# A change to a kernel

A Trainium2 kernel in Tile. Each change is traced through the code before it is run; then its result is given, and at the end why.

## The inputs

From the reference program:

~~~python
D_MODEL = 1024
BATCH = 1
SEQ = 512
DEPTH = 1
DEC_BATCH = 8
DEC_SEQ = 4
PAST_LEN = 256
PAGE_SIZE = 128
D_CONV = 512
CONV_WIDTH = 3
N_HEADS = 8
HEAD_DIM = 64
D_ATTN = N_HEADS * HEAD_DIM
Q_BLOCK = 128
N_GROUPS = 4
EXPERTS_PER_GROUP = 4
N_EXPERTS = N_GROUPS * EXPERTS_PER_GROUP
TOP_K = 2
D_EXPERT = 512
LN_EPS = 1e-5
DEEPNORM_ALPHA = (2 * DEPTH) ** 0.25
DEEPNORM_BETA = (8 * DEPTH) ** -0.25
N_IN = 3 * D_CONV + 3 * D_ATTN + N_HEADS + 2 * D_MODEL
SPLIT_POINTS = (D_CONV, 2 * D_CONV, 3 * D_CONV,
                3 * D_CONV + D_ATTN, 3 * D_CONV + 2 * D_ATTN, 3 * D_CONV + 3 * D_ATTN,
                3 * D_CONV + 3 * D_ATTN + N_HEADS, 3 * D_CONV + 3 * D_ATTN + N_HEADS + D_MODEL)
kernel_name = 'hybrid_conv_fox_hmoe_decode_step'
_drawn_inputs = setup_inputs
def setup_inputs(seed: int = 0) -> dict:
    key = jax.random.key(seed)
    ks = jax.random.split(key, 24)
    n_pages = PAST_LEN // PAGE_SIZE
    n_used = DEC_BATCH * n_pages
    n_pool = n_used + (n_used + 3) // 4
    f32 = jnp.float32
    nrm = lambda k, shape, s: jax.random.normal(k, shape, f32) * s
    page_table = jax.random.permutation(ks[0], n_pool)[:n_used].reshape(DEC_BATCH, n_pages).astype(jnp.int32)
    return {
        'x_prompt': nrm(ks[1], (BATCH, SEQ, D_MODEL), 1.0),
        'x_sample': nrm(ks[2], (DEC_BATCH, DEC_SEQ, D_MODEL), 1.0),
        'cache_k': nrm(ks[3], (DEPTH, n_pool, PAGE_SIZE, N_HEADS, HEAD_DIM), 1.0),
        'cache_v': nrm(ks[4], (DEPTH, n_pool, PAGE_SIZE, N_HEADS, HEAD_DIM), 1.0),
        'cache_logf': jax.nn.log_sigmoid(3.0 + nrm(ks[5], (DEPTH, n_pool, PAGE_SIZE, N_HEADS), 1.0)),
        'state_conv': nrm(ks[6], (DEPTH, DEC_BATCH, CONV_WIDTH - 1, D_CONV), 0.5),
        'page_table': page_table,
        'w_in': nrm(ks[7], (DEPTH, D_MODEL, N_IN), D_MODEL ** -0.5),
        'b_f': 3.0 + nrm(ks[8], (DEPTH, N_HEADS), 0.5),
        'conv_w': nrm(ks[9], (DEPTH, CONV_WIDTH, D_CONV), 0.5),
        'w_conv_out': nrm(ks[10], (DEPTH, D_CONV, D_MODEL), D_CONV ** -0.5),
        'w_attn_out': nrm(ks[11], (DEPTH, D_ATTN, D_MODEL), D_ATTN ** -0.5),
        'w_o': nrm(ks[12], (DEPTH, D_MODEL, D_MODEL), DEEPNORM_BETA * D_MODEL ** -0.5),
        'ln1_g': 1.0 + nrm(ks[13], (DEPTH, D_MODEL), 0.05),
        'ln1_b': nrm(ks[14], (DEPTH, D_MODEL), 0.02),
        'w_group': nrm(ks[15], (DEPTH, D_MODEL, N_GROUPS), D_MODEL ** -0.5),
        'w_router': nrm(ks[16], (DEPTH, D_MODEL, N_EXPERTS), D_MODEL ** -0.5),
        'w1': nrm(ks[17], (DEPTH, N_EXPERTS, D_MODEL, D_EXPERT), D_MODEL ** -0.5),
        'w3': nrm(ks[18], (DEPTH, N_EXPERTS, D_MODEL, D_EXPERT), D_MODEL ** -0.5),
        'w2': nrm(ks[19], (DEPTH, N_EXPERTS, D_EXPERT, D_MODEL), DEEPNORM_BETA * D_EXPERT ** -0.5),
        'ln2_g': 1.0 + nrm(ks[20], (DEPTH, D_MODEL), 0.05),
        'ln2_b': nrm(ks[21], (DEPTH, D_MODEL), 0.02),
    }
def setup_inputs(seed=0):
    import zlib
    import numpy as np
    out = dict(_drawn_inputs(seed))
    spreads = {}
    factors = {'cache_logf': 4.753, 'ln2_b': 2.755}
    for name, (base, spread) in spreads.items():
        noise = np.random.default_rng([zlib.crc32(name.encode()), seed]).standard_normal(out[name].shape)
        drawn = base * np.exp(spread * noise) if base else spread * noise
        out[name] = __import__('jax').numpy.asarray(drawn.astype(out[name].dtype))
    for name, factor in factors.items():
        out[name] = (out[name] * factor).astype(out[name].dtype)
    return out
~~~

## The kernel

This version passes the check below. Parts that the changes do not touch are left out, as marked.

~~~python
from contextlib import ExitStack
import concourse.bass as bass
import concourse.tile as tile
from concourse import mybir
from concourse._compat import with_exitstack
from concourse.masks import make_identity
import concourse._compat as _compat
def _quiet(msg, *args, **kwargs):
    kwargs.pop("level", None)
_compat.warn_once_per_call_stack = _quiet
_compat.log.warn_once_per_call_stack = _quiet
F32 = mybir.dt.float32
F32R = mybir.dt.float32r
BF = mybir.dt.bfloat16
I32 = mybir.dt.int32
AF = mybir.ActivationFunctionType
ALU = mybir.AluOpType
AX = mybir.AxisListType.X
PSUM = bass.MemoryType.PSUM
D = 1024
NPR = 512
NSM = 32
T = NPR + NSM
HT = T // 2
NT = 5
NH = 8
HD = 64
PG = 128
NE = 16
NG = 4
EG = 4
NR = NG + NE
DE = 512
EPS = 1e-5
ALPHA = 2.0 ** 0.25
CAP = 128
BIG = 1.0e30
FAR = 8192.0
NRB = 7
AHEAD = 5
THR0 = 16
YB = 3
NXG = 3
VW = 260
LATE = tuple(range(NRB + 6, NRB + 11))
C_XC, C_BG, C_CG, C_Q, C_K, C_V, C_FG, C_GA, C_GB = 0, 512, 1024, 1536, 2048, 2560, 3072, 3080, 4104
@with_exitstack
def layer_kernel(ctx: ExitStack, tc: tile.TileContext, i_, o_):
    nc = tc.nc
    mm = nc.tensor.matmul
    x_p = i_["x_prompt"].rearrange("a s d -> (a s) d")
    x_s = i_["x_sample"].rearrange("a s d -> (a s) d")
# ... lines 53 to 77 left out
    cs_o = o_[9].rearrange("l a r c -> (l a r) c")
    def rows_of(t):
        return 128 if t < 4 else NSM
    x1d = tc.dram_tile([T, D], F32, name="x1d")
    acc = tc.dram_tile([T, D], F32, name="acc")
    cdr = tc.dram_tile([NH, NPR], F32, name="cdr")
    const = ctx.enter_context(tc.tile_pool(name="const", bufs=1))
    base_p = ctx.enter_context(tc.tile_pool(name="basep", bufs=1))
    psum = ctx.enter_context(tc.tile_pool(name="psum", bufs=1, space=PSUM))
    ph1 = ExitStack()
    p1 = ph1.enter_context(tc.tile_pool(name="p1", bufs=1))
    def big(name, shape, dt=F32):
        return base_p.tile(shape, dt, name=name, tag="big", bufs=3)
    def ps_mm(name):
        return psum.tile([128, 2, 512], F32, name=name, tag="mm", bufs=2)
    def ps_s(name):
        return psum.tile([128, 512], F32, name=name, tag="s", bufs=2)
    def ps_t(name):
        return psum.tile([128, 4, 128], F32, name=name, tag="t", bufs=1)
    def ps_o(name):
        return psum.tile([128, 4, 128], F32, name=name, tag="o", bufs=1)
    def split(src, shape, name, eng=None):
        h = base_p.tile(shape, F32R, name=name + "h", tag="wh", bufs=4)
        l = base_p.tile(shape, F32R, name=name + "l", tag="wl", bufs=4)
        nc.scalar.activation(h, src, AF.Copy)
        (eng or nc.vector).tensor_sub(l, src, h.bitcast(F32))
        return h, l
    def mm3(out, ah, al, bh, bl, first, last):
        mm(out, al, bh, start=first, stop=False)
        mm(out, ah, bl, start=False, stop=False)
        mm(out, ah, bh, start=False, stop=last)
    ident = const.tile([128, 128], F32, name="ident")
    make_identity(nc, ident)
    def f8(name, dt=F32, shape=None):
        return p1.tile(shape or [128, 4, T], dt, name=name, tag="f8", bufs=5)
    def raw_tile(name, w=256):
        return base_p.tile([128, 8, w], F32, name=name, tag="raw", bufs=2)
    def raw_in(c0, name, w=256):
        r = raw_tile(name, w)
        nc.sync.dma_start(r, w_in[:, :, c0:c0 + w])
        return r
    xa = [f8(f"xa{a}", shape=[128, 2, D]) for a in range(3)]
    def x_in(t):
        n = rows_of(t)
        nc.sync.dma_start(xa[t // 2][:n, t % 2], x_p[t * 128:(t + 1) * 128, :] if t < 4 else x_s)
    x_in(0)
    rv = [raw_tile("wv0", VW)]
# ... lines 125 to 130 left out
    bfb = p1.tile([128, NH], F32, name="bfb")
    nc.gpsimd.dma_start(bfb, i_["b_f"].to_broadcast([128, NH]))
    cw = p1.tile([128, 3, 4], F32, name="cw")
    nc.gpsimd.dma_start(cw, i_["conv_w"].rearrange("l j (f p) -> p (l j) f", p=128),
                        allow_slow_non_contiguous=True)
    st_sb = p1.tile([16, 512], F32, name="st_sb", tag="stsb")
    nc.gpsimd.dma_start(st_sb, st_rows)
    ptb = p1.tile([128, 16], I32, name="ptb")
    nc.gpsimd.dma_start(ptb, ptab.rearrange("n j -> (n j)").unsqueeze(0).to_broadcast([128, 16]))
    pt16 = p1.tile([16, 1], I32, name="pt16")
    for j in range(2):
        nc.gpsimd.dma_start(pt16[8 * j:8 * j + 8, :], ptab[:, j:j + 1])
    wrr = const.tile([128, 8, NR], F32, name="wrr")
    nc.gpsimd.dma_start(wrr[:, :, :NG], w_g)
    nc.gpsimd.dma_start(wrr[:, :, NG:], w_r)
    gb = const.tile([128, 2, 8], F32, name="gb")
# ... lines 147 to 151 left out
    def x_feat(t):
        n = rows_of(t)
        cs = slice(t * 128, t * 128 + n)
        pm = ps_mm("xT").rearrange("p a (k c) -> p (a k) c", k=4)
        for k in range(8):
            nc.tensor.transpose(pm[:, k, :n], xa[t // 2][:n, t % 2, k * 128:(k + 1) * 128], ident[:n, :n])
        nc.scalar.activation(xth[:, :, cs], pm[:, :, :n], AF.Copy)
        nc.vector.tensor_sub(xtl[:, :, cs], pm[:, :, :n], xth[:, :, cs].bitcast(F32))
        if t == NT - 1:
            nc.vector.tensor_copy(smp, pm[:, :, :n])
    smp = const.tile([128, 8, NSM], F32, name="smp")
    sel = const.tile([128, NSM], F32, name="sel")
    halves = [(0, slice(0, HT)), (1, slice(HT, T))]
    def sample_rows(name, w_of, n, part):
        pm = ps_mm(name)
        for i in range(2):
            for c in range(4):
                k = 2 * c + i
                mm(pm[32 * c:32 * c + 32, 0, :n], smp[:, k], w_of(k), start=i == 0, stop=i == 1,
                   skip_group_check=True)
        nc.scalar.activation(part[:, :n], pm[:, 0, :n], AF.Copy)
        mm(pm[:NSM, 1, :n], sel, part[:, :n], start=True, stop=True)
        return pm[:NSM, 1, :n]
    v = p1.tile([128, NT, 512], F32, name="v")
    zf = p1.tile([128, NT, NH], F32, name="zf")
# ... lines 177 to 179 left out
    for un in range(2):
        hl = [split(rv[un][:, a:min(a + 3, 8)], [128, min(3, 8 - a), VW], "wv") for a in (0, 3, 6)]
        def w_of(k):
            return hl[k // 3][0][:, k % 3], hl[k // 3][1][:, k % 3]
        for t in (range(NT) if un == 0 else (4, 0, 1, 2, 3)):
            n = rows_of(t)
            if un == 0 and t + 1 < NT:
                x_feat(t + 1)
            if t < 4:
                pm = ps_mm("pv")
                ts = slice(t * 128, t * 128 + n)
                for k in range(8):
                    mm3(pm[:n, 0, :VW], xth[:, k, ts], xtl[:, k, ts], *w_of(k), k == 0, k == 7)
                pv = pm[:n, 0, :VW]
            else:
                part = p1.tile([128, VW], F32, name="vpart", tag="at_t", bufs=2)
                pv = sample_rows("pvs", lambda k: rv[un][:, k], VW, part)
            if un == 0:
                nc.scalar.activation(v[:n, t, :VW], pv, AF.Copy)
            else:
                nc.scalar.activation(v[:n, t, VW:], pv[:, :512 - VW], AF.Copy)
                nc.vector.tensor_add(zf[:n, t], pv[:, 512 - VW:], bfb[:n])
    nc.gpsimd.dma_start(vp_o.rearrange("(t p) c -> p t c", p=128), v[:, :4])
    nc.gpsimd.dma_start(vs_o, v[:NSM, 4])
    zz = zf.rearrange("p t h -> p (t h)")
    lft = p1.tile([128, NT, NH], F32, name="lft")
    def fs(name):
        return p1.tile([128, NT * NH], F32, name=name)
    az, ez, u, lu = fs("az"), fs("ez"), fs("uz"), fs("lu")
    nc.scalar.activation(az, zz, AF.Abs)
    nc.scalar.activation(ez, az, AF.Exp, scale=-1.0)
# ... lines 211 to 220 left out
    identb = const.tile([128, 128], BF, name="identb")
    nc.vector.tensor_copy(identb, ident)
    ones = p1.tile([128, 288], F32, name="ones")
    nc.gpsimd.memset(ones, 1.0)
    upto = p1.tile([128, 128], F32, name="upto")
    nc.gpsimd.affine_select(upto, ones[:, :128], pattern=[[1, 128]], compare_op=ALU.is_ge, fill=0.0,
                            base=0, channel_multiplier=-1)
    upto4 = p1.tile([NSM, NSM], F32, name="upto4")
# ... lines 229 to 231 left out
    cmask = p1.tile([128, 128], BF, name="cmask")
# ... lines 233 to 235 left out
    later = p1.tile([128, 128], F32, name="later")
    nc.gpsimd.affine_select(later, ones[:, :128], pattern=[[-1, 128]], compare_op=ALU.is_gt, fill=0.0,
                            base=0, channel_multiplier=1)
    before = const.tile([128, 128], BF, name="before")
    nc.gpsimd.affine_select(before, ones[:, :128], pattern=[[1, 128]], compare_op=ALU.is_gt, fill=0.0,
                            base=0, channel_multiplier=-1)
    onesb = const.tile([128, 128], BF, name="onesb")
    nc.gpsimd.memset(onesb, 1.0)
    rsel = p1.tile([NH, 4, NH, 4], F32, name="rsel")
# ... lines 245 to 247 left out
    prow = const.tile([128, 1], I32, name="prow")
    nc.gpsimd.iota(prow, pattern=[[0, 1]], base=0, channel_multiplier=1)
    pcol = const.tile([128, 1], F32, name="pcol")
    nc.vector.tensor_copy(pcol, prow)
    slot = const.tile([128, 128], BF, name="slot")
    nc.gpsimd.iota(slot, pattern=[[1, 128]], base=1, channel_multiplier=0,
                   allow_small_or_imprecise_dtypes=True)
    if CAP < 128:
        nc.vector.memset(slot[:, CAP:], -5.0)
    rn = p1.tile([128, 2], F32, name="rn")
    rni = p1.tile([128, 2], I32, name="rni")
# ... lines 259 to 261 left out
    coln = p1.tile([128, 2, 8, 4], F32, name="coln", tag="trc", bufs=2)
# ... lines 263 to 266 left out
    smask = p1.tile([128, 2, 32], BF, name="smask")
    for g in range(2):
        a = p1.tile([128, 32], F32, name="sma", tag="tra", bufs=2)
        b = p1.tile([128, 32], F32, name="smb", tag="trb", bufs=2)
# ... lines 271 to 276 left out
    pgi = p1.tile([128, 16], I32, name="pgi")
    nc.vector.tensor_scalar(pgi, ptb, float(PG), pcol, op0=ALU.mult, op1=ALU.add)
    pages = big("pages", [128, 8, 512])
    def page(rows, x, slot_):
        nc.gpsimd.indirect_dma_start(out=pages[:, slot_], out_offset=None, in_=rows,
                                     in_offset=bass.IndirectOffsetOnAxis(ap=pgi[:, x:x + 1], axis=0))
    for x in range(8):
        page(ck_rows, x, x)
    def proj_steps(wh, wl, box, name="pj"):
        pm = ps_mm(name)
        for hf, cs in halves:
            for k in range(8):
                mm3(pm[:, hf, :HT], wh[:, k], wl[:, k], xth[:, k, cs], xtl[:, k, cs], k == 0, k == 7)
                if k == 3:
                    yield
            if hf == 0:
                yield
        box.append(pm[:, :, :HT])
    def proj(wh, wl):
        box = []
        for _ in proj_steps(wh, wl, box):
            pass
        return box[0]
    def h2(ap):
        return ap.rearrange("p (a b) -> p a b", a=2)
    def cols(raw, c, name):
        return split(raw[:, :, c * 128:(c + 1) * 128], [128, 8, 128], name)
    qT, kT = f8("qT"), f8("kT")
    def qk_steps(un):
        raws = [raw_in(c0 + 256 * un, "wqk") for c0 in (C_Q, C_K)]
        for c in range(2):
            for dst, raw, sc in ((qT, raws[0], HD ** -0.5), (kT, raws[1], 1.0)):
                box = []
                yield from proj_steps(*cols(raw, c, "wqk"), box)
                nc.scalar.activation(h2(dst[:, 2 * un + c]), box[0], AF.Copy, scale=sc)
                yield
    stT = p1.tile([128, 4, 16], F32, name="stT")
    ych, ycl = f8("ych", F32R), f8("ycl", F32R)
    ctl = p1.tile([128, 4, 2 + 16], F32, name="ctl")
    def conv_steps():
        for un in range(2):
# ... lines 318 to 321 left out
            for c in range(2):
# ... lines 323 to 325 left out
                cg = p1.tile([128, T], F32, name="cg", tag="tra", bufs=2)
# ... lines 327 to 331 left out
                U = p1.tile([128, 2 + NPR + 48], F32, name="U", tag="trb", bufs=2)
# ... lines 333 to 339 left out
                V = p1.tile([128, T], F32, name="V", tag="trc", bufs=2)
# ... lines 341 to 353 left out
            for c in range(2):
# ... lines 355 to 357 left out
                V = vs[c]
# ... lines 359 to 362 left out
    def run(gen, n=10 ** 9):
        for _ in range(n):
            if next(gen, run) is run:
                return
# ... lines 367 to 375 left out
    cq = p1.tile([128, 4, NH], F32, name="cq")
    nc.vector.tensor_copy(cq.rearrange("p t h -> p (t h)"), cpv[:, :32])
    esb = p1.tile([NH, NSM], F32, name="esb")
# ... lines 379 to 382 left out
    nege = p1.tile([NH, NSM], F32, name="nege")
# ... lines 384 to 392 left out
    cc = p1.tile([NH, NPR], F32, name="cc", tag="stsb")
# ... lines 394 to 396 left out
    def later_steps():
        yield from qk_steps(1)
        yield from conv_steps()
    rest = later_steps()
    OT = f8("OT")
    ckbs = {}
    def scores(pr, i):
        if i == 0:
            ckbs[pr] = p1.tile([128, 2, NPR], F32, name="ckb", tag="ckb", bufs=2)
# ... lines 406 to 408 left out
        nm = p1.tile([128, 3, 2], F32, name="nm", tag="nm", bufs=4)
        out = []
        for hh in range(2):
            rs = slice(64 * hh, 64 * hh + 64)
            S = ps_s("S")
# ... lines 414 to 419 left out
            tt = p1.tile([128, 512], F32, name="at_t", tag="at_t", bufs=2)
# ... lines 421 to 423 left out
            pp = p1.tile([128, 512], F32, name="at_p", tag="at_p", bufs=4)
# ... lines 425 to 428 left out
        for hh in range(2):
            nc.vector.tensor_scalar(out[hh][:, :n], out[hh][:, :n], nm[:, 2, hh:hh + 1], None, op0=ALU.mult)
        return out
    def weights_t(i, pp):
        ptp = ps_mm("ptp")
        for hh in range(2):
            for j in range(i + 1):
                nc.tensor.transpose(ptp[:, hh, j * 128:(j + 1) * 128], pp[hh][:, j * 128:(j + 1) * 128], ident)
        pt = p1.tile([128, 2, 512], F32, name="at_pt", tag="at_pt", bufs=2)
        n = 128 * (i + 1)
        nc.scalar.activation(pt[:, :, :n], ptp[:, :, :n], AF.Copy)
        return pt
    def values(pr, i, pt):
        po = (ps_t if i % 2 else ps_o)("po")[:, 0]
        for j in range(i + 1):
            for hh in range(2):
                h = 2 * pr + hh
                mm(po[64 * hh:64 * hh + 64], v[:, j, h * HD:(h + 1) * HD], pt[:, hh, j * 128:(j + 1) * 128],
                   start=j == 0, stop=j == i, skip_group_check=True)
        nc.scalar.activation(OT[:, pr, i * 128:(i + 1) * 128], po, AF.Copy)
    jobs = [(pr, i) for pr in range(4) for i in range(4)]
    pp = scores(*jobs[0])
    for x, (pr, i) in enumerate(jobs):
        if x == 13:
            lg = p1.tile([16, PG, NH], F32, name="lg", tag="ckb", bufs=2)
# ... lines 454 to 465 left out
    lt = p1.tile([128, 16, NH], F32, name="lt", tag="lt")
# ... lines 467 to 473 left out
    dd = p1.tile([128, 2, 64], F32, name="dd", tag="dd")
    nc.vector.tensor_copy(dd, dps[:, 0].rearrange("p (a b) -> p a b", a=2))
    for g in range(2):
        tg = NPR + 16 * g
        qbd = p1.tile([128, 4, 4, 32], F32, name="qbd", tag="at_t", bufs=2)
# ... lines 479 to 485 left out
        eqr = p1.tile([NH, 4, NH, 4], F32, name="eqr", tag="eqr")
# ... lines 487 to 490 left out
        dde = p1.tile([128, 2, 32, 4], F32, name="dde", tag="dde")
# ... lines 492 to 494 left out
        S = ps_s("Ss")
# ... lines 496 to 503 left out
        for x in range(8):
# ... lines 505 to 509 left out
            kt = p1.tile([128, 4, 128], F32, name="kt", tag="at_pt", bufs=2)
# ... lines 511 to 516 left out
        nm = p1.tile([128, 3], F32, name="nms", tag="nm", bufs=4)
        nc.vector.tensor_reduce(nm[:, 0:1], S[:, :288], axis=AX, op=ALU.max, negate=True)
        pp = p1.tile([128, 288], F32, name="sp", tag="at_t", bufs=2)
# ... lines 520 to 526 left out
        pt = p1.tile([128, 3, 128], F32, name="spt", tag="at_pt", bufs=2)
# ... lines 528 to 530 left out
        po = ps_o("spo").rearrange("p a b -> p (a b)")
# ... lines 532 to 539 left out
        so = p1.tile([128, 512], F32, name="so", tag="at_p", bufs=4)
# ... lines 541 to 553 left out
    for t in range(NT):
# ... lines 555 to 558 left out
        ko = p1.tile([128, 4, 128], F32, name="ko", tag="at_pt", bufs=2)
# ... lines 560 to 567 left out
    cpo = p1.tile([2, 512], F32, name="cpo", tag="tra", bufs=2)
# ... lines 569 to 573 left out
    cso = p1.tile([16, 512], F32, name="cso", tag="tra", bufs=2)
    nc.vector.tensor_copy(cso, cps[:16].rearrange("p a b -> p (a b)"))
    nc.gpsimd.dma_start(cs_o, cso)
    def raw_4k(src, name, tag="raw"):
        r = base_p.tile([128, 4, 512], F32, name=name, tag=tag, bufs=2)
        nc.sync.dma_start(r, src)
        return r
    mix = big("mix", [128, 8, T])
    def branch(w_out, c_gate, sh, sl, first):
        for un in range(4):
# ... lines 584 to 587 left out
            for c in range(2):
# ... lines 589 to 591 left out
                e = p1.tile([128, T], F32, name="sg", tag="tra", bufs=2)
# ... lines 593 to 603 left out
                else:
                    nc.vector.tensor_mul(h2(e), h2(e), py[:, :, :HT])
                    nc.vector.tensor_add(mix[:, f], mix[:, f], e)
    branch(w_co, C_GA, ych, ycl, True)
    oth, otl = f8("oth", F32R), f8("otl", F32R)
    for f in range(4):
        nc.scalar.activation(oth[:, f], OT[:, f], AF.Copy)
        nc.vector.tensor_sub(otl[:, f], OT[:, f], oth[:, f].bitcast(F32))
    branch(w_ao, C_GB, oth, otl, False)
    mxh, mxl = big("mxh", [128, 8, T], F32R), big("mxl", [128, 8, T], F32R)
    for f in range(8):
        nc.scalar.activation(mxh[:, f], mix[:, f], AF.Copy)
        nc.vector.tensor_sub(mxl[:, f], mix[:, f], mxh[:, f].bitcast(F32))
    nc.vector.tensor_copy(smp, mix[:, :, NPR:])
    ph1.close()
    raw_o = [raw_4k(w_o[:, 4 * a:4 * a + 4, n * 512:(n + 1) * 512], "wo") for n in range(2) for a in range(2)]
    p2 = ctx.enter_context(tc.tile_pool(name="p2", bufs=1))
    rbig = big("rbig", [128, 4, D])
    xgs = []
    for b in range(NXG):
        xgs.append(p2.tile([128, D], F32, name=f"xg{b}"))
# ... lines 625 to 627 left out
    for t in range(4):
        nc.sync.dma_start(res[t], x_p[t * 128:(t + 1) * 128, :])
    x_load = nc.sync.dma_start(rsm[:NSM], x_s)
    def lnw(i, w):
        for a, nm_ in enumerate((f"ln{i}_g", f"ln{i}_b")):
            nc.sync.dma_start(w[a], i_[nm_].to_broadcast([128, D]))
        return w
    wr3 = p2.tile([128, 2, 8, 32], F32, name="wr3", tag="xgh", bufs=1)
# ... lines 636 to 640 left out
    def small(name, shape, dt=F32):
        return p2.tile([128] + shape, dt, name=name)
    def bc(ap, k):
        return ap.unsqueeze(len(ap.shape)).to_broadcast(list(ap.shape) + [k])
    order = (4, 0, 1, 2, 3)
# ... lines 646 to 654 left out
    stt = p2.tile([128, NT, 2, 6], F32, name="stt")
    mvs = p2.tile([128, NT, 5], F32, name="mvs")
    def ln_stats(z, n, t, a):
        nc.vector.bn_stats(stt[:n, t, a], z[:n, a * 512:(a + 1) * 512])
    def ln_scale(n, t, eps=EPS):
        m = mvs[:n, t]
        nc.vector.bn_aggr(m[:, 0:2], stt[:n, t])
        nc.vector.tensor_scalar(m[:, 2:3], m[:, 1:2], eps, None, op0=ALU.add)
        nc.scalar.activation(m[:, 2:3], m[:, 2:3], AF.Sqrt)
        nc.vector.reciprocal(m[:, 3:4], m[:, 2:3])
        return m
    def refine(m):
        v, r, q = m[:, 1:2], m[:, 3:4], m[:, 4:5]
        nc.vector.scalar_tensor_tensor(q, v, EPS / ALPHA ** 2, r, op0=ALU.add, op1=ALU.mult)
        nc.vector.scalar_tensor_tensor(q, q, -0.5, r, op0=ALU.mult, op1=ALU.mult)
        nc.vector.scalar_tensor_tensor(r, q, 1.5, r, op0=ALU.add, op1=ALU.mult)
    warm = p2.tile([128, 1], F32, name="warm")
    nc.vector.memset(warm, 1.0)
    def warm_sqrt():
        nc.scalar.activation(warm, warm, AF.Sqrt)
# ... lines 675 to 679 left out
    lpart = p2.tile([128, NT, 128], F32, name="lpart", tag="xgl", bufs=1)
# ... lines 681 to 684 left out
    def parts_of(x, n, cm=None):
# ... lines 686 to 690 left out
        zT = p2.tile([128, 4, 128], F32, name="zT", tag=("hh", "hl")[x % 2], bufs=1)
# ... lines 692 to 705 left out
        dv = p2.tile([128, 5, 4, 4], F32, name="dv", tag="dv", bufs=2)
# ... lines 707 to 719 left out
    def ln1_out(x):
# ... lines 721 to 723 left out
        x1 = p2.tile([128, D], F32, name="x1", tag="y", bufs=YB)
# ... lines 725 to 733 left out
        def start_acc():
            nc.sync.dma_start(acc[t * 128:t * 128 + m, :], x1[:m])
# ... lines 736 to 738 left out
    for n in range(2):
        cs = slice(n * 512, (n + 1) * 512)
        hl = []
# ... lines 742 to 745 left out
        for x, t in enumerate(order):
            if (n, x) == (0, 3):
                ones2 = p2.tile([128, 128], F32, name="ones2", tag="soh", bufs=2)
                nc.gpsimd.memset(ones2, 1.0)
                wsum = p2.tile([128, 2, 32], F32, name="wsum", tag="dv", bufs=2)
# ... lines 751 to 753 left out
                nc.vector.tensor_copy(cb.rearrange("p a j -> p (a j)"), pcb[:, :64])
            m = rows_of(t)
            if t < 4:
                pm = ps_mm("po")
                ts = slice(t * 128, t * 128 + m)
                for k in range(8):
                    wh, wl = hl[k // 2]
                    mm3(pm[:m, 0], mxh[:, k, ts], mxl[:, k, ts], wh[:, k % 2], wl[:, k % 2], k == 0, k == 7)
                po = pm[:m, 0]
            else:
                part = p2.tile([128, 512], F32, name="opart", tag="su", bufs=1)
                po = sample_rows("pos", lambda k: raw_o[2 * n + k // 4][:, k % 4], 512, part)
            nc.vector.scalar_tensor_tensor(res[t][:m, cs], res[t][:m, cs], ALPHA, po, op0=ALU.mult, op1=ALU.add)
            ln_stats(res[t], m, t, n)
            if n == 1:
                sc = ln_scale(m, t)
                cm = p2.tile([128, NR], F32, name="cm", tag="cm", bufs=2)
                nc.vector.tensor_scalar(cm[:m], cb[:m, 0, :NR], sc[:, 0:1], None, op0=ALU.mult)
                nc.vector.scalar_tensor_tensor(sc[:, 4:5], sc[:, 0:1], -1.0, sc[:, 3:4], op0=ALU.mult, op1=ALU.mult)
            if todo:
                todo.pop()()
            todo.append(lambda x=x, n=n: parts_of(x, n))
            if n == 1:
                def both(x=x, cm=cm):
                    parts_of(x, 1, cm)
                    if x < NT - 1:
                        ln1_out(x)()
# ... lines 781 to 786 left out
    pos = small("pos", [NT, NE], BF)
    nc.vector.scalar_tensor_tensor(pos.rearrange(flat), pps[:, :NT * NE], 1.0, asf.rearrange(flat),
                                   op0=ALU.add, op1=ALU.mult)
    gat = small("gat", [NE])
    gix = small("gix", [NE], I32)
    onehot = {}
    def onehots(e):
        oh = p2.tile([128, NT, 128], BF, name="soh", tag="soh", bufs=2)
        nc.vector.tensor_tensor(oh, slot.unsqueeze(1).to_broadcast([128, NT, 128]), bc(pos[:, :, e], 128),
                                op=ALU.is_equal)
        onehot[e] = oh
        return oh
    def to_index(e, me):
        nc.vector.tensor_scalar(gix[:, e:e + 1], me, FAR, None, op0=ALU.add)
    def place(e):
        pmt = ps_s("pmt")
        oh = onehots(e)
        for x in range(NT):
            mm(pmt[:, :5], oh[:, x], mv[:, x, e], start=x == 0, stop=x == NT - 1)
        me = p2.tile([128, 1], F32, name="me", tag="me", bufs=2)
        nc.vector.tensor_reduce(me, pmt[:, 0:2], axis=AX, op=ALU.add)
        to_index(e, me)
        nc.vector.tensor_reduce(gat[:, e:e + 1], pmt[:, 2:5], axis=AX, op=ALU.add)
    def gather(e):
        return nc.gpsimd.indirect_dma_start(out=xgs[e % NXG], out_offset=None, in_=x1d,
                                     in_offset=bass.IndirectOffsetOnAxis(ap=gix[:, e:e + 1], axis=0),
                                     bounds_check=T - 1, oob_is_err=False)
    def place_early(e):
        oh = onehots(e)
        pm0 = ps_s("pm0")
        for x in range(NT):
            for a in range(2):
                mm(pm0[:, :1], oh[:, x], tokc[:, x, a:a + 1], start=x + a == 0, stop=x + a == NT)
        to_index(e, pm0[:, :1])
        return gather(e)
    def gates_early(e):
        oh = onehot[e]
        pg0 = ps_s("pg0")
        for x in range(NT):
            mm(pg0[:, :3], oh[:, x], mv[:, x, e, 2:5], start=x == 0, stop=x == NT - 1)
        nc.vector.tensor_reduce(gat[:, e:e + 1], pg0[:, :3], axis=AX, op=ALU.add)
# ... lines 828 to 836 left out
    pick = p2.tile([128, NT, NE], F32, name="pick", tag="dv", bufs=2)
    m1, m2, gm = small("m1", [NT]), small("m2", [NT]), small("gm", [NT])
    nc.vector.tensor_mul(pick, oh1, el)
    nc.vector.tensor_reduce(m1, pick, axis=AX, op=ALU.add)
    nc.vector.tensor_mul(pick, oh2, el)
    nc.vector.tensor_reduce(m2, pick, axis=AX, op=ALU.add)
    ge = small("ge", [NT, 4])
    nc.vector.tensor_mul(ge, goh, gl)
    nc.vector.tensor_reduce(gm, ge, axis=AX, op=ALU.add)
# ... lines 846 to 848 left out
    nc.vector.tensor_reduce(pg, ge, axis=AX, op=ALU.add)
# ... lines 850 to 861 left out
    gr = p2.tile([128, NT, NE], F32, name="gr", tag="dv", bufs=2)
# ... lines 863 to 876 left out
    nc.vector.tensor_reduce(pmax, pos.rearrange(flat), axis=AX, op=ALU.max)
# ... lines 878 to 886 left out
    def raw_e(src, name):
        kind = ring_order[ring["n"] % len(ring_order)]
        ring["n"] += 1
        if kind == "big0":
            ring["big"] = big("wb", [128, 2, 4, 512])
        if kind[:3] == "big":
            r = ring["big"][:, int(kind[3])]
        elif kind == "raw":
            r = base_p.tile([128, 4, 512], F32, name=name, tag="raw", bufs=2)
        else:
            r = p2.tile([128, 4, 512], F32, name=name, tag="rawb", bufs=NRB)
        if ring["n"] in LATE:
            with tc.issue_after(first.ins):
                ld = nc.gpsimd.dma_start(r, src)
        elif ring["n"] == NRB + 5:
            with tc.issue_after(last_acc.written.ins):
                ld = nc.scalar.dma_start(r, src)
        else:
            with tc.issue_after(x_load.ins):
                ld = nc.sync.dma_start(r, src)
        loads.append(ld)
        if ring["n"] > THR0:
            tc.add_manual_dep(ld.ins, loads[-1 - AHEAD].ins.name,
                              mybir.DependencyInfo(mybir.DependencyClass.Sync, mybir.DependencyReason.DATA),
                              reason="bounded queue of weight loads")
        return r
    def pieces(raw, name):
        out = []
        for b in range(2):
            ring["p"] += 1
            out.append(split(raw[:, 2 * b:2 * b + 2], [128, 2, 512], name,
                             nc.gpsimd if ring["p"] <= 4 else None))
        return out
    def x_t(e):
        xh = p2.tile([128, 8, 128], F32R, name="xgh", tag="xgh", bufs=1)
        xl = p2.tile([128, 8, 128], F32R, name="xgl", tag="xgl", bufs=1)
        for q in range(2):
            pp = (ps_t if q == 0 else ps_o)("xgT")
            for k in range(4):
                nc.tensor.transpose(pp[:, k], xgs[e % NXG][:, (4 * q + k) * 128:(4 * q + k + 1) * 128], ident)
            sl = slice(4 * q, 4 * q + 4)
            nc.scalar.activation(xh[:, sl], pp, AF.Copy)
            nc.vector.tensor_sub(xl[:, sl], pp, xh[:, sl].bitcast(F32))
        return xh, xl
    def up(e, i, pab, xh, xl):
        for a in range(2):
            raw = raw_e((w1, w3)[i][:, e, 4 * a:4 * a + 4], "we")
            hl = pieces(raw, "we")
            for kk in range(4):
                k = 4 * a + kk
                wh, wl = hl[kk // 2]
                mm3(pab[:, i], xh[:, k], xl[:, k], wh[:, kk % 2], wl[:, kk % 2], k == 0, k == 7)
    def glu(pab):
        su = p2.tile([128, 512], F32, name="su", tag="su", bufs=1)
        nc.scalar.activation(su, pab[:, 0], AF.Silu)
        nc.vector.tensor_mul(su, su, pab[:, 1])
        return su
    def h_t(su):
        pp = ps_t("hT")
        for k in range(4):
            nc.tensor.transpose(pp[:, k], su[:, k * 128:(k + 1) * 128], ident)
        hh = p2.tile([128, 4, 128], F32R, name="hh", tag="hh", bufs=1)
        hl_ = p2.tile([128, 4, 128], F32R, name="hl", tag="hl", bufs=1)
        nc.scalar.activation(hh, pp, AF.Copy)
        nc.vector.tensor_sub(hl_, pp, hh.bitcast(F32))
        return hh, hl_
    def raw_down(e, n):
        return raw_e(w2[:, e, :, n * 512:(n + 1) * 512], "wd")
    def down_half(e, n, hh, hl_, raw=None):
        raw = raw or raw_down(e, n)
        hl = pieces(raw, "wd")
        py = ps_s("py")
        for k in range(4):
            wh, wl = hl[k // 2]
            mm3(py, hh[:, k], hl_[:, k], wh[:, k % 2], wl[:, k % 2], k == 0, k == 3)
        return py
    def down(e, hh, hl_):
        y = p2.tile([128, D], F32, name="y", tag="y", bufs=YB)
        for n in range(2):
            py = down_half(e, n, hh, hl_)
            nc.scalar.activation(y[:, n * 512:(n + 1) * 512], py, AF.Copy, scale=gat[:, e:e + 1])
        nc.gpsimd.indirect_dma_start(out=acc,
                                     out_offset=bass.IndirectOffsetOnAxis(ap=gix[:, e:e + 1], axis=0), in_=y, in_offset=None, bounds_check=T - 1, oob_is_err=False,
                                     compute_op=ALU.add)
    nxt = x_t(0)
    su = None
    for e in range(NE):
        pab = ps_mm("pab")
        cur = nxt
        up(e, 0, pab, *cur)
        if e == 0:
            for a in range(2):
                gates_early(a)
            for a in range(2, NXG + 1):
                place(a)
                gather(a)
        if su is not None:
            ht = h_t(su)
        up(e, 1, pab, *cur)
        if e + 1 < NE:
            nxt = x_t(e + 1)
        if e + 1 + NXG < NE:
            place(e + 1 + NXG)
            gather(e + 1 + NXG)
        if su is not None:
            down(e - 1, *ht)
        su = glu(pab)
        if e == NE // 2:
            top = nc.values_load(flagi[:1, 0:1], min_val=0, max_val=T)
    E = NE - 1
    ohp = psum.tile([128, NT, 128], BF, name="ohp", tag="o", bufs=1)
    for x in range(NT):
        nc.tensor.transpose(ohp[:, x], onehot[E][:, x], identb)
    ohT = p2.tile([128, NT, 128], F32R, name="ohT", tag="xgh", bufs=1)
    nc.vector.tensor_copy(ohT, ohp)
    lraw = [raw_down(E, n) for n in range(2)]
    zt = []
    for x, t in enumerate(order):
        if x % 2 == 0:
            zz = p2.tile([128, 2, D], F32, name="z", tag="rawb", bufs=NRB)
        zt.append(zz[:, x % 2])
        nc.sync.dma_start(zt[x][:rows_of(t)], acc[t * 128:t * 128 + rows_of(t), :])
    lw = p2.tile([128, 2, D], F32, name="lnw", tag="rawb", bufs=NRB)
    ln_g, ln_b = lnw(2, [lw[:, a] for a in range(2)])
    warm_sqrt()
    ht = h_t(su)
    yh = p2.tile([128, D], F32R, name="yh", tag="y", bufs=YB)
    yl = p2.tile([128, D], F32R, name="yl", tag="y", bufs=YB)
    for n in range(2):
        py = down_half(E, n, *ht, lraw[n])
        cs = slice(n * 512, (n + 1) * 512)
        nc.scalar.activation(yh[:, cs], py, AF.Copy, scale=gat[:, E:E + 1])
        nc.vector.scalar_tensor_tensor(yl[:, cs], py, gat[:, E:E + 1], yh[:, cs].bitcast(F32), op0=ALU.mult,
                                       op1=ALU.subtract)
    def finish(t, z):
        m = rows_of(t)
        for a in range(2):
            ln_stats(z, m, t, a)
        sc = ln_scale(m, t, EPS / ALPHA ** 2)
        refine(sc)
        nc.vector.scalar_tensor_tensor(sc[:, 4:5], sc[:, 0:1], -1.0, sc[:, 3:4], op0=ALU.mult, op1=ALU.mult)
        o = z
        nc.scalar.activation(o[:m], z[:m], AF.Identity, bias=sc[:, 4:5], scale=sc[:, 3:4])
        nc.vector.tensor_mul(o[:m], o[:m], ln_g[:m])
        nc.gpsimd.tensor_add(o[:m], o[:m], ln_b[:m])
        dst = y_p[t * 128:(t + 1) * 128, :] if t < 4 else y_s
        nc.sync.dma_start(dst, o[:m])
    for x, t in enumerate(order):
        m = rows_of(t)
        pz = ps_mm("pz")
        for n in range(2):
            cs = slice(n * 512, (n + 1) * 512)
            mm(pz[:m, n], ohT[:, x, :m], yl[:, cs], start=True, stop=False)
            mm(pz[:m, n], ohT[:, x, :m], yh[:, cs], start=False, stop=True)
        z3 = zt[x].rearrange("p (n c) -> p n c", n=2)
        nc.vector.tensor_add(z3[:m], z3[:m], pz[:m])
        finish(t, zt[x])
    with tc.If(top > CAP):
        yo = p2.tile([128, D], F32, name="yo", tag="xgl", bufs=1)
        nc.vector.tensor_add(yo, yh.bitcast(F32), yl.bitcast(F32))
        nc.gpsimd.indirect_dma_start(out=acc, out_offset=bass.IndirectOffsetOnAxis(ap=gix[:, E:E + 1], axis=0),
                                     in_=yo, in_offset=None, bounds_check=T - 1, oob_is_err=False,
                                     compute_op=ALU.add)
        govd = tc.dram_tile([NE, 128, NT], F32, name="govd")
        nc.sync.dma_start(govd.rearrange("e p t -> p t e"), over, allow_slow_non_contiguous=True)
        bo = big("bo", [128, 4, D])
        base = [bo[:, t] for t in range(4)] + [xgs[0]]
        for t in range(NT):
            m = rows_of(t)
            nc.sync.dma_start(base[t][:m], acc[t * 128:t * 128 + m, :])
        with tc.For_i(0, NE, 1) as e:
            gov = p2.tile([128, NT], F32, name="gov")
            nc.sync.dma_start(gov.unsqueeze(1), govd[bass.ds(e, 1)].rearrange("e p t -> p e t"))
            wup = []
            for w in (w1, w3):
                wt = big("wt", [128, 1, 8, 512])
                nc.sync.dma_start(wt, w[:, bass.ds(e, 1)])
                wup.append(wt)
            wdn = []
            for n in range(2):
                wt = p2.tile([128, 1, 4, 512], F32, name="wt2", tag="rawb", bufs=NRB)
                nc.sync.dma_start(wt, w2[:, bass.ds(e, 1), :, n * 512:(n + 1) * 512])
                wdn.append(wt)
            for t in range(NT):
                m = rows_of(t)
                xt = p2.tile([128, D], F32, name="xt", tag="xgl", bufs=1)
                nc.sync.dma_start(xt[:m], x1d[t * 128:t * 128 + m, :])
                xT = p2.tile([128, 8, 128], F32, name="xoT", tag="xgh", bufs=1)
                for q in range(2):
# ... lines 1076 to 1084 left out
                su = p2.tile([128, 512], F32, name="suo", tag="su", bufs=1)
# ... lines 1086 to 1090 left out
                hT = p2.tile([128, 4, 128], F32, name="hoT", tag="hh", bufs=1)
# ... lines 1092 to 1101 left out
_INS = ['x_prompt', 'x_sample', 'cache_k', 'cache_v', 'cache_logf', 'state_conv', 'page_table',
        'w_in', 'b_f', 'conv_w', 'w_conv_out', 'w_attn_out', 'w_o', 'ln1_g', 'ln1_b',
        'w_group', 'w_router', 'w1', 'w3', 'w2', 'ln2_g', 'ln2_b']
_OUTS = [((1, 512, 1024), 'float32'), ((8, 4, 1024), 'float32'),
# ... lines 1106 to 1108 left out
def kernel(**inputs):
# ... lines 1110 to 1116 left out
    for name in _INS:
        a = _np.ascontiguousarray(inputs[name])
        arrays[f"in_{name}_dram"] = a
        ins[name] = nc.dram_tensor(f"in_{name}_dram", a.shape, _mybir.dt.from_np(a.dtype), kind="ExternalInput").ap()
    for i, (shape, dtype) in enumerate(_OUTS):
        dt = _mybir.dt.from_np(_np.dtype(dtype))
        outs.append(nc.dram_tensor(f"out_{i}_dram", shape, dt, kind="ExternalOutput").ap())
# ... lines 1124 to 1128 left out
~~~

## The check

Each version is built for the chip and then run in the instruction-level simulator with its race detector on. The run must end, and the outputs must be finite and agree with the reference within bounds. A version can fail by a data race, a semaphore race, a deadlock, NaN or inf, wrong values, a read of memory that it has not written, or a refusal by the build. The simulator fills memory that was never written with NaN and refuses most reads of bytes that still belong to an earlier tile. Tile gives a tile its slot at its first write; tiles of one tag take their slots in the order in which the code first writes them, while other ready work may be reordered; a deadlock over slots is found when the kernel is built.

## Change 1, to the kernel above

~~~diff
--- before.py
+++ after.py
@@ -36,10 +36,11 @@
 CAP = 128
 BIG = 1.0e30
 FAR = 8192.0
-NRB = 7
+NRB = 8
+KC = 3
 AHEAD = 5
 THR0 = 16
-YB = 3
+YB = 2
 NXG = 3
 VW = 260
 LATE = tuple(range(NRB + 6, NRB + 11))
@@ -159,10 +160,10 @@
         nc.vector.tensor_sub(xtl[:, :, cs], pm[:, :, :n], xth[:, :, cs].bitcast(F32))
         if t == NT - 1:
             nc.vector.tensor_copy(smp, pm[:, :, :n])
-    smp = const.tile([128, 8, NSM], F32, name="smp")
+    smp = p1.tile([128, 8, NSM], F32, name="smp")
     sel = const.tile([128, NSM], F32, name="sel")
     halves = [(0, slice(0, HT)), (1, slice(HT, T))]
-    def sample_rows(name, w_of, n, part):
+    def sample_rows(name, smp, w_of, n, part):
         pm = ps_mm(name)
         for i in range(2):
             for c in range(4):
@@ -193,7 +194,7 @@
                 pv = pm[:n, 0, :VW]
             else:
                 part = p1.tile([128, VW], F32, name="vpart", tag="at_t", bufs=2)
-                pv = sample_rows("pvs", lambda k: rv[un][:, k], VW, part)
+                pv = sample_rows("pvs", smp, lambda k: rv[un][:, k], VW, part)
             if un == 0:
                 nc.scalar.activation(v[:n, t, :VW], pv, AF.Copy)
             else:
@@ -614,10 +615,11 @@
     for f in range(8):
         nc.scalar.activation(mxh[:, f], mix[:, f], AF.Copy)
         nc.vector.tensor_sub(mxl[:, f], mix[:, f], mxh[:, f].bitcast(F32))
-    nc.vector.tensor_copy(smp, mix[:, :, NPR:])
     ph1.close()
     raw_o = [raw_4k(w_o[:, 4 * a:4 * a + 4, n * 512:(n + 1) * 512], "wo") for n in range(2) for a in range(2)]
     p2 = ctx.enter_context(tc.tile_pool(name="p2", bufs=1))
+    msm = p2.tile([128, 8, NSM], F32, name="msm", tag="soh", bufs=2)
+    nc.vector.tensor_copy(msm, mix[:, :, NPR:])
     rbig = big("rbig", [128, 4, D])
     xgs = []
     for b in range(NXG):
@@ -762,7 +764,7 @@
                 po = pm[:m, 0]
             else:
                 part = p2.tile([128, 512], F32, name="opart", tag="su", bufs=1)
-                po = sample_rows("pos", lambda k: raw_o[2 * n + k // 4][:, k % 4], 512, part)
+                po = sample_rows("pos", msm, lambda k: raw_o[2 * n + k // 4][:, k % 4], 512, part)
             nc.vector.scalar_tensor_tensor(res[t][:m, cs], res[t][:m, cs], ALPHA, po, op0=ALU.mult, op1=ALU.add)
             ln_stats(res[t], m, t, n)
             if n == 1:
@@ -941,20 +943,23 @@
         nc.scalar.activation(su, pab[:, 0], AF.Silu)
         nc.vector.tensor_mul(su, su, pab[:, 1])
         return su
-    def h_t(su):
+    def h_t(su, tag=None):
         pp = ps_t("hT")
         for k in range(4):
             nc.tensor.transpose(pp[:, k], su[:, k * 128:(k + 1) * 128], ident)
-        hh = p2.tile([128, 4, 128], F32R, name="hh", tag="hh", bufs=1)
-        hl_ = p2.tile([128, 4, 128], F32R, name="hl", tag="hl", bufs=1)
+        if tag:
+            both = p2.tile([128, 8, 128], F32R, name="hhl", tag=tag, bufs=1)
+            hh, hl_ = both[:, :4], both[:, 4:]
+        else:
+            hh = p2.tile([128, 4, 128], F32R, name="hh", tag="hh", bufs=1)
+            hl_ = p2.tile([128, 4, 128], F32R, name="hl", tag="hl", bufs=1)
         nc.scalar.activation(hh, pp, AF.Copy)
         nc.vector.tensor_sub(hl_, pp, hh.bitcast(F32))
         return hh, hl_
     def raw_down(e, n):
         return raw_e(w2[:, e, :, n * 512:(n + 1) * 512], "wd")
-    def down_half(e, n, hh, hl_, raw=None):
-        raw = raw or raw_down(e, n)
-        hl = pieces(raw, "wd")
+    def down_half(e, n, hh, hl_):
+        hl = pieces(raw_down(e, n), "wd")
         py = ps_s("py")
         for k in range(4):
             wh, wl = hl[k // 2]
@@ -965,9 +970,28 @@
         for n in range(2):
             py = down_half(e, n, hh, hl_)
             nc.scalar.activation(y[:, n * 512:(n + 1) * 512], py, AF.Copy, scale=gat[:, e:e + 1])
-        nc.gpsimd.indirect_dma_start(out=acc,
-                                     out_offset=bass.IndirectOffsetOnAxis(ap=gix[:, e:e + 1], axis=0), in_=y, in_offset=None, bounds_check=T - 1, oob_is_err=False,
+        nc.gpsimd.indirect_dma_start(out=acc, out_offset=bass.IndirectOffsetOnAxis(ap=gix[:, e:e + 1], axis=0),
+                                     in_=y, in_offset=None, bounds_check=T - 1, oob_is_err=False,
                                      compute_op=ALU.add)
+    E0 = NE - KC
+    yhl, ohT = {}, {}
+    def onehots_t(e):
+        if not ohT:
+            ohT["all"] = p2.tile([128, KC, NT, 128], F32R, name="ohT", tag="rawb", bufs=NRB)
+        ohp = psum.tile([128, NT, 128], BF, name="ohp", tag="o", bufs=1)
+        for x in range(NT):
+            nc.tensor.transpose(ohp[:, x], onehot[e][:, x], identb)
+        ohT[e] = ohT["all"][:, e - E0]
+        nc.vector.tensor_copy(ohT[e], ohp)
+    def down_kept(e, hh, hl_):
+        yhl[e] = p2.tile([128, 2, D], F32R, name="yhl", tag="rawb", bufs=NRB)
+        yh, yl = yhl[e][:, 0], yhl[e][:, 1]
+        for n in range(2):
+            py = down_half(e, n, hh, hl_)
+            cs = slice(n * 512, (n + 1) * 512)
+            nc.scalar.activation(yh[:, cs], py, AF.Copy, scale=gat[:, e:e + 1])
+            nc.vector.scalar_tensor_tensor(yl[:, cs], py, gat[:, e:e + 1], yh[:, cs].bitcast(F32), op0=ALU.mult,
+                                           op1=ALU.subtract)
     nxt = x_t(0)
     su = None
     for e in range(NE):
@@ -988,36 +1012,29 @@
         if e + 1 + NXG < NE:
             place(e + 1 + NXG)
             gather(e + 1 + NXG)
+        if e == NE - 1:
+            su = glu(pab)
+            ht2 = h_t(su, "xgl")
         if su is not None:
-            down(e - 1, *ht)
-        su = glu(pab)
+            (down if e - 1 < E0 else down_kept)(e - 1, *ht)
+        if e < NE - 1:
+            su = glu(pab)
+        if e >= E0:
+            onehots_t(e)
         if e == NE // 2:
             top = nc.values_load(flagi[:1, 0:1], min_val=0, max_val=T)
-    E = NE - 1
-    ohp = psum.tile([128, NT, 128], BF, name="ohp", tag="o", bufs=1)
+    zt = []
+    def z_load(x):
+        t = order[x]
+        if x % 2 == 0:
+            zt.append(p2.tile([128, 2, D], F32, name="z", tag="rawb", bufs=NRB))
+        nc.sync.dma_start(zt[-1][:rows_of(t), x % 2], acc[t * 128:t * 128 + rows_of(t), :])
+    down_kept(NE - 1, *ht2)
     for x in range(NT):
-        nc.tensor.transpose(ohp[:, x], onehot[E][:, x], identb)
-    ohT = p2.tile([128, NT, 128], F32R, name="ohT", tag="xgh", bufs=1)
-    nc.vector.tensor_copy(ohT, ohp)
-    lraw = [raw_down(E, n) for n in range(2)]
-    zt = []
-    for x, t in enumerate(order):
-        if x % 2 == 0:
-            zz = p2.tile([128, 2, D], F32, name="z", tag="rawb", bufs=NRB)
-        zt.append(zz[:, x % 2])
-        nc.sync.dma_start(zt[x][:rows_of(t)], acc[t * 128:t * 128 + rows_of(t), :])
+        z_load(x)
     lw = p2.tile([128, 2, D], F32, name="lnw", tag="rawb", bufs=NRB)
     ln_g, ln_b = lnw(2, [lw[:, a] for a in range(2)])
     warm_sqrt()
-    ht = h_t(su)
-    yh = p2.tile([128, D], F32R, name="yh", tag="y", bufs=YB)
-    yl = p2.tile([128, D], F32R, name="yl", tag="y", bufs=YB)
-    for n in range(2):
-        py = down_half(E, n, *ht, lraw[n])
-        cs = slice(n * 512, (n + 1) * 512)
-        nc.scalar.activation(yh[:, cs], py, AF.Copy, scale=gat[:, E:E + 1])
-        nc.vector.scalar_tensor_tensor(yl[:, cs], py, gat[:, E:E + 1], yh[:, cs].bitcast(F32), op0=ALU.mult,
-                                       op1=ALU.subtract)
     def finish(t, z):
         m = rows_of(t)
         for a in range(2):
@@ -1034,19 +1051,22 @@
     for x, t in enumerate(order):
         m = rows_of(t)
         pz = ps_mm("pz")
-        for n in range(2):
-            cs = slice(n * 512, (n + 1) * 512)
-            mm(pz[:m, n], ohT[:, x, :m], yl[:, cs], start=True, stop=False)
-            mm(pz[:m, n], ohT[:, x, :m], yh[:, cs], start=False, stop=True)
-        z3 = zt[x].rearrange("p (n c) -> p n c", n=2)
+        for e in range(E0, NE):
+            for n in range(2):
+                cs = slice(n * 512, (n + 1) * 512)
+                mm(pz[:m, n], ohT[e][:, x, :m], yhl[e][:, 1, cs], start=e == E0, stop=False)
+                mm(pz[:m, n], ohT[e][:, x, :m], yhl[e][:, 0, cs], start=False, stop=e == NE - 1)
+        z = zt[x // 2][:, x % 2]
+        z3 = z.rearrange("p (n c) -> p n c", n=2)
         nc.vector.tensor_add(z3[:m], z3[:m], pz[:m])
-        finish(t, zt[x])
+        finish(t, z)
     with tc.If(top > CAP):
-        yo = p2.tile([128, D], F32, name="yo", tag="xgl", bufs=1)
-        nc.vector.tensor_add(yo, yh.bitcast(F32), yl.bitcast(F32))
-        nc.gpsimd.indirect_dma_start(out=acc, out_offset=bass.IndirectOffsetOnAxis(ap=gix[:, E:E + 1], axis=0),
-                                     in_=yo, in_offset=None, bounds_check=T - 1, oob_is_err=False,
-                                     compute_op=ALU.add)
+        for e in range(E0, NE):
+            yo = p2.tile([128, D], F32, name="yo", tag="xgl", bufs=1)
+            nc.vector.tensor_add(yo, yhl[e][:, 0].bitcast(F32), yhl[e][:, 1].bitcast(F32))
+            nc.gpsimd.indirect_dma_start(out=acc, out_offset=bass.IndirectOffsetOnAxis(ap=gix[:, e:e + 1], axis=0),
+                                         in_=yo, in_offset=None, bounds_check=T - 1, oob_is_err=False,
+                                         compute_op=ALU.add)
         govd = tc.dram_tile([NE, 128, NT], F32, name="govd")
         nc.sync.dma_start(govd.rearrange("e p t -> p t e"), over, allow_slow_non_contiguous=True)
         bo = big("bo", [128, 4, D])
@@ -1064,7 +1084,7 @@
                 wup.append(wt)
             wdn = []
             for n in range(2):
-                wt = p2.tile([128, 1, 4, 512], F32, name="wt2", tag="rawb", bufs=NRB)
+                wt = base_p.tile([128, 1, 4, 512], F32, name="wt2", tag="raw", bufs=2)
                 nc.sync.dma_start(wt, w2[:, bass.ds(e, 1), :, n * 512:(n + 1) * 512])
                 wdn.append(wt)
             for t in range(NT):
~~~

### Trace

1. The hunks, in the diff's order.
 - Constants: `NRB` 7 to 8, `KC = 3` new, `YB` 3 to 2. `LATE` and the `NRB + 5` position shift by one.
 - `smp` moves from `const` to `p1`, and `sample_rows` takes it as an argument.
 - `msm` is new in `p2`, tag `soh`, bufs=2, copied from `mix`.
 - `h_t` gains a `tag`; with it one tile `hhl` [128, 8, 128] stands for `hh` and `hl`.
 - `down_half` loses its `raw` argument.
 - `onehots_t` is new: `ohT["all"]` in tag `rawb`, `ohp` in PSUM tag `o`, reading `onehot[e]`.
 - `down_kept` is new: `yhl[e]` in tag `rawb`.
 - Expert loop: at e = 15 `glu` and `h_t(su, "xgl")` come before the down step; `onehots_t(e)` runs for e >= 13.
 - Tail: loads by `z_load`, and sums over three experts into `pz`.
 - The `If` branch: three scatters, and `wt2` moves to tag `raw` of `base_p`.

2. Shapes against slots. A `rawb` slot is 4 * 512 * 4 = 8192 bytes. `ohT["all"]` needs 3 * 5 * 128 * 4 = 7680, `yhl` 2 * 1024 * 4 = 8192, `z` and `lw` 8192 each. `hhl` is 8 * 128 * 4 = 4096, the size of `xgl`. `msm` is 8 * 32 * 4 = 1024, below the 1280 of `soh`. `wt2` is 8192, and a `raw` tile is up to 8 * 260 * 4 = 8320. All fit. The pools from `p2` on grow by 8192 - 4096 - 1024 = 3072 bytes; the total cannot be formed, since lines are left out.

3. `smp` and `msm`. In the value projection `smp` is written by `x_feat(4)`, called at t = 3 of un = 0, before the sample use at t = 4. `msm` is written from `mix[:, :, NPR:]` before `rbig` asks for a `big` slot, so `mix` is still whole. Its reads are at x = 0 for n = 0 and n = 1. Later `soh` tiles are `ones2`, made at `(n, x) == (0, 3)`, and then the one-hots. The first one-hot waits for the reads of `msm`, which need no one-hot. This place closes.

4. Tail slots. Held together at the end are `ohT["all"]`, three `yhl`, three `z` (five row blocks in pairs) and `lw`: 1 + 3 + 3 + 1 = 8, equal to `NRB`. That closes exactly, provided that earlier ring tiles drain.

5. `h_t(su, "xgl")` at e = 15. The tag's previous tile is `xl` of `x_t(15)`, last read by `up(15, 1)`, which is written before it. No `x_t(16)` exists. `ht` at that point is `h_t` of expert 14, and `down_kept(14, *ht)` uses it. That closes.

6. The one-hots. Question: does `onehot[e]` still hold expert e's bytes when `onehots_t(e)` reads it? The writer is `oh = p2.tile([128, NT, 128], BF, name="soh", tag="soh", bufs=2)` inside `onehots(e)`, called by `place(e)`. In the loop, `if e + 1 + NXG < NE: place(e + 1 + NXG)` is `place(e + 4)`. First trip, e = 0: `place(2)`, `place(3)`, then `place(4)`. Middle trip, e = 9: `place(13)`. At e = 10 `place(14)`, at e = 11 `place(15)`, at e = 12 and after none. So `onehot[13]`, `[14]`, `[15]` are three tiles of a tag with two slots.

7. Who holds the slots at e = 11. `onehot[13]` has one and `onehot[14]` the other. `onehot[15]` needs the slot of `onehot[13]`. The last reader of `onehot[13]` is now the transpose `nc.tensor.transpose(ohp[:, x], onehot[e][:, x], identb)` in `onehots_t(13)`, written at the end of trip e = 13. A tile's slot is released only after all its accessors. So the `is_equal` write of `onehot[15]` waits for transposes written two trips later. The earlier code read only `onehot[15]`, the tag's last tile, so it had no such wait.

8. Is that only a delay? Ready work may be reordered, so the question is whether the transposes of trip 13 can run before `onehot[15]` exists. They need `onehot[13]`, `identb` and a slot of PSUM tag `o`, bufs=1. The first writes of `o` here go in code order: `x_t(13)` at e = 12, `x_t(14)` at e = 13, then `ohp` for 13. So `x_t(14)` must come first.

9. What `x_t(14)` needs. Its `xh` and `xl` take tags `xgh` and `xgl`, bufs=1, so they wait for the last matmuls of `up(13, 1)` on `x_t(13)`'s tiles. `up(13, ...)` splits its weights into tags `wh` and `wl`, bufs=4, in code order, behind the pieces of `up(12, ...)` and of `down(10, ...)`.

10. What `down(10)` needs. At e = 11 the code order is `place(15)`, `gather(15)`, then `down(10, *ht)`. `place(15)` takes `pmt = ps_s("pmt")`, and `down_half` takes `py = ps_s("py")`, both tag `s`, bufs=2. By the tag order the first write of `py` follows that of `pmt`. The first matmul into `pmt` reads `oh`, that is `onehot[15]`, not yet written. So `py` of `down(10)` waits.

11. The pieces of `down(10)`: each `down_half` makes two pieces, so two halves fill the four slots of `wh` and of `wl`. They are freed only by the matmuls into `py`. The pieces of `up(12, 0)` come next in the tag and find no slot.

12. The cycle. `onehot[15]` waits for `ohp` of 13; that waits for `x_t(14)` in tag `o`; that for `up(13)`; that for `wh`/`wl` slots held by `down(10)`; that for `pmt` of `place(15)` in tag `s`; that for `onehot[15]`. Could `x_t(15)` or another path break it? `x_t(15)` follows `gather(15)` and lies further down the same chain. Every link is a printed tag order or data dependence, so no schedule escapes. The failure is certain.

13. Remaining places. In `pz`, bank n of the tile gets `start=e == E0` once per n and row block, six matmuls per bank, the last with `stop`; the two n are in different banks. That is clean: the Trainium skill says that a starting matmul clears accumulate bits over its own 2 KiB bank. The scatters in the `If` add to `acc` after the `z` loads were written, and Tile orders DRAM accesses by history. The new operands of `down_kept` are PSUM and SBUF reads on ScalarE and VectorE, legal for both; the transposes read bf16 into a bf16 PSUM tile.

14. Weighing. The space growth of 3072 bytes is open but unproved. The circular wait over `soh`, with three one-hots wanted in two slots and the reader two trips behind the writer, holds on every schedule. The forecast is that slot allocation finds the cycle when the kernel is built.

Verdict before the run: it deadlocks (chance of passing: 4 in 100).

### Result

The version deadlocked.

~~~text
DeadlockException: Deadlock detected!
Tile soh_6989 (needed by I-6990, InstTensorTensor from kernel.py::797) is waiting for a slot of tag 'soh' (without tag= or offset=, a tile's tag is its name) of pool 'p2' (bufs=2); all of that tag's slots are held by soh_6624, soh_6806.
Tile weh_7061 (needed by I-7063, InstActivation from kernel.py::103) is waiting for a slot of tag 'wh' of pool 'basep' (bufs=4); all of that tag's slots are held by wdh_7006, wdh_7010, wdh_7030, wdh_7034.
Tile xgT_7331 (needed by I-7332, InstMatmult from kernel.py::928) is waiting for a slot of tag 'o' of pool 'psum' (bufs=1); all of that tag's slots are held by xgT_7165.
Tile xgh_7156 (needed by I-7170, InstActivation from kernel.py::930) is waiting for a slot of tag 'xgh' (without tag= or offset=, a tile's tag is its name) of pool 'p2' (bufs=1); all of that tag's slots are held by xgh_6972.
Tile xgT_7158 (needed by I-7159, InstMatmult from kernel.py::928) is waiting for a slot of tag 't' of pool 'psum' (bufs=1); all of that tag's slots are held by hT_7103.
Tile hh_7108 (needed by I-7110, InstActivation from kernel.py::956) is waiting for a slot of tag 'hh' (without tag= or offset=, a tile's tag is its name) of pool 'p2' (bufs=1); all of that tag's slots are held by hh_6924.
If the tiles on a line above must be live at the same time, raise bufs= for their tag or give some of them another tag.
  line 1144, in kernel: with _tile.TileContext(nc) as tc:
~~~

## Trying a fix

Steps 6 to 12 found this fault. In the message soh_6989 is `onehot[15]`, its holders soh_6624 and soh_6806 are `onehot[13]` and `onehot[14]`, and weh_7061 meets the full `wh` tag of step 11. The repair must transpose each kept one-hot before the second placement after it.

~~~diff
--- before.py
+++ after.py
@@ -1013,4 +1013,6 @@
             place(e + 1 + NXG)
             gather(e + 1 + NXG)
+            if e + 1 + NXG >= E0:
+                onehots_t(e + 1 + NXG)
         if e == NE - 1:
             su = glu(pab)
@@ -1020,6 +1022,4 @@
         if e < NE - 1:
             su = glu(pab)
-        if e >= E0:
-            onehots_t(e)
         if e == NE // 2:
             top = nc.values_load(flagi[:1, 0:1], min_val=0, max_val=T)
~~~

The transposes of 13, 14 and 15 move to trips 9, 10 and 11. `onehot[15]` then waits only for transposes of trip 9, and `ohp` follows `x_t(10)` in tag `o`. The new cost is that `ohT` holds one `rawb` slot from trip 9, leaving seven for the ring; the tail still needs exactly eight. No bytes are added. A fault in the unrun tail or the unproved space total is the remaining risk. Chance of passing: 83 in 100.

The patched version passed the check.

The run confirms that the one-hots of experts 13 to 15 can be kept in two `soh` slots once they are transposed in trips 9 to 11, and that the tail's eight `rawb` tiles pass; the patched version was not run on a chip. The patch cures the fault and keeps `KC = 3`. It gives up one `rawb` slot of the weight ring from trip 9 on, where change 1 gave it up from trip 13. The sentence that the repair must transpose each kept one-hot early is too strict: a third `soh` slot, 1280 bytes more, would also break this ring, but it was not run and its space is not shown to fit.

## Why change 1 failed

The rule, from the check's text and the message: first writes of a tag keep code order, and when all of the tag's slots are held the next waits. With two `soh` slots, and the one-hot in between held late too, the last read of a one-hot must therefore not depend on anything that waits for the second one-hot after it.

Before the change that held. `place(e)` and `gates_early(e)` read their one-hots before the next but one was placed, and the only late transposes read `onehot[15]`, after which nothing more in the printed code takes a slot of `soh`.

On a chip. The build stops while the instructions are being ordered, so no program exists and nothing reaches a chip.

The trace in hindsight. The forecast was right, for the real cause. Steps 6 to 12 decided it: three late-read one-hots in two slots, which alone would be a delay, and a reader of the first that waits behind the write of the third. The message shows the tags `soh`, `o` and `wh` of the chain of steps 10 to 12, but it does not list tag `s`; that link rests on the code alone. The message closes the ring earlier than the trace's `up(13)`, at `up(12, ...)` through `xgh_6972`; both waits stand.

Step 7 is false in "The earlier code read only `onehot[15]`": `gates_early(a)` also reads `onehot[0]` and `onehot[1]`. Those reads are written before `place(2)`, so they add no such wait.

The patched version settles that the space growth of 3072 bytes, left open in steps 2 and 14, fits with `KC = 3`, since the patch adds no tile and changes no size.

To carry over. When a change keeps more tiles of a rotating tag for a later read, count the tiles live between the first write and the new last reader against `bufs`. Then follow the waiting write through each tag the reader needs, in code order, to see whether it comes back to itself.
